# A change to a kernel

A Trainium2 kernel in raw Bass. Each change is traced through the code before it is run; then its result is given, and at the end why.

## The inputs

From the reference program:

~~~python
D_MODEL = 1024
BATCH = 1
SEQ = 128
DEPTH = 4
DEC_BATCH = 1
DEC_SEQ = 256
PAST_LEN = 128
GRID_W = 64
N_MIXERS = 3
N_GDN = (DEPTH + 2) // 3
N_GQA = (DEPTH + 1) // 3
N_MLA = DEPTH // 3
GDN_HEADS = 8
GDN_DK = 128
GDN_DV = 128
GDN_CONV = 5
GDN_CHUNK = 64
GDN_QKV = GDN_HEADS * (2 * GDN_DK + GDN_DV)
GDN_IN = GDN_QKV + GDN_HEADS * GDN_DV + 4 * GDN_HEADS
DT_MIN = 0.001
DT_MAX = 0.1
GQA_HEADS = 8
GQA_KV_HEADS = 2
GQA_GROUP = GQA_HEADS // GQA_KV_HEADS
GQA_HEAD_DIM = 128
GQA_IN = (GQA_HEADS + 2 * GQA_KV_HEADS) * GQA_HEAD_DIM
MLA_HEADS = 8
MLA_Q_LORA = 512
MLA_KV_LORA = 256
MLA_NOPE = 128
MLA_ROPE = 64
MLA_V = 128
MLA_IN = MLA_Q_LORA + MLA_KV_LORA + MLA_ROPE
N_EXPERTS = 16
N_GROUPS = 4
EXPERTS_PER_GROUP = N_EXPERTS // N_GROUPS
GROUP_SCORE_TOPK = 2
TOP_K = 2
D_EXPERT = 256
ROPE_THETA = 10000.0
Q_BLOCK = 128
ALPHA = (2 * DEPTH) ** 0.25
BETA_INIT = (8 * DEPTH) ** -0.25
NORM_EPS = 1e-6
kernel_name = "hybrid_flow_trunk_ctx_prefix_step"
~~~

The reference program's inputs, by name, type and shape:

~~~text
x_prompt: float32 [1, 128, 1024]
x_sample: float32 [1, 256, 1024]
state_gdn: float32 [1, 2, 2, 8, 128, 128]
cache_gqa_k: float32 [1, 1, 128, 2, 128]
cache_gqa_v: float32 [1, 1, 128, 2, 128]
cache_mla_ckv: float32 [1, 1, 128, 256]
cache_mla_krope: float32 [1, 1, 128, 64]
c: float32 [1, 1024]
c_ctx: float32 [1024]
w_ada: float32 [4, 1024, 6144]
b_ada: float32 [4, 6144]
ln_mix_g: float32 [4, 1024]
ln_mix_b: float32 [4, 1024]
ln_ffn_g: float32 [4, 1024]
ln_ffn_b: float32 [4, 1024]
gdn_w_in: float32 [2, 1024, 4128]
gdn_conv: float32 [2, 5, 3072]
gdn_a_log: float32 [2, 2, 8]
gdn_dt_bias: float32 [2, 2, 8]
gdn_norm_g: float32 [2, 128]
gdn_w_out: float32 [2, 1024, 1024]
gqa_w_in: float32 [1, 1024, 1536]
gqa_q_norm: float32 [1, 128]
gqa_k_norm: float32 [1, 128]
gqa_w_out: float32 [1, 1024, 1024]
mla_w_in: float32 [1, 1024, 832]
mla_q_norm: float32 [1, 512]
mla_kv_norm: float32 [1, 256]
mla_w_q_up: float32 [1, 512, 1536]
mla_w_kv_up: float32 [1, 256, 2048]
mla_w_out: float32 [1, 1024, 1024]
router_w: float32 [1024, 16]
router_b: float32 [16]
moe_w_gate: float32 [4, 16, 1024, 256]
moe_w_up: float32 [4, 16, 1024, 256]
moe_w_down: float32 [4, 16, 256, 1024]
~~~

## The kernel

This version passes the check below. Parts that the changes do not touch are left out, as marked.

~~~python
from collections import namedtuple
from contextlib import ExitStack
import numpy as np
import concourse.bass as bass
from concourse import mybir
F32 = mybir.dt.float32
F32R = mybir.dt.float32r
I32 = mybir.dt.int32
ALU = mybir.AluOpType
ACT = mybir.ActivationFunctionType
AX = mybir.AxisListType
P = 128
# ... lines 13 to 161 left out
CONST_COLS = 0
# ... lines 163 to 168 left out
PARAMS = {}
PARAM_COLS = 0
for _name, _n in [("cond", KT * 2), ("b_ada", DEPTH * 48), ("ln_g", DEPTH * 2 * KT), ("ln_b", DEPTH * 2 * KT),
# ... lines 172 to 174 left out
    PARAMS[_name] = (PARAM_COLS, _n)
    PARAM_COLS += _n
# ... lines 177 to 239 left out
        before = SCAN_STEPS.index((seg, k - 1)) if k else None
# ... lines 241 to 278 left out
def trunk(nc, I, O):
    unit_at, n_units = unit_plan()
    with ExitStack() as ctx:
# ... lines 282 to 285 left out
        def sems(names):
            return [sem(n) for n in names.split()]
# ... lines 288 to 290 left out
        con = sb("con", [P, CONST_COLS])
        par = sb("par", [P, PARAM_COLS])
# ... lines 293 to 304 left out
        def C(name, rows=P):
            o, n = CONSTS[name]
            return con[0:rows, o:o + n]
        def R(name):
            o, n = PARAMS[name]
            return par[:, o:o + n]
# ... lines 311 to 331 left out
        ln_g = R("ln_g").rearrange("p (l k) -> p l k", k=KT)
# ... lines 333 to 362 left out
        g_state = c(2, 2, P)
        g_y = c(2, P)
        g_v2 = c(2, 2, P)
        c = Carve()
        a_p = c(2, T)
        a_pt = c(2, 3, P)
        a_st = c(2, 4)
        a_tmp = c(2, LAT)
        shared = c.at
        q_qkv = c(12, T)
        q_sq = c(10, T)
        q_kall = c(2, NK)
        q_vall = c(2, NK // P, P)
        q_root = c(H * TT)
        c = Carve()
        c(shared)
        m_c = c(6, T)
        m_sq = c(6, T)
        m_kr = c(T)
        m_ckv = c(2, NK)
        m_krall = c(NK)
        m_qn = c(4, T)
        m_qr = c(2, T)
        m_kn = c(4, NK)
        m_v = c(2, NK // P, 2 * P)
        m_root = c(TT)
        e_yhi, e_ylo = sb("e_yhi", [P, D], F32R), sb("e_ylo", [P, D], F32R)
        e_put = sb("e_put", [P, 2, T], F32R)
        e_hidT = sb("e_hidT", [P, 2, 2, 2, P], F32R)
        e_hi, e_lo = sb("e_hi", [P, TT, D], F32R), sb("e_lo", [P, TT, D], F32R)
        e_pick = sb("e_pick", [P, TT, 2 * P], F32R)
        spare = bufh[:, :, :].rearrange("p k t -> p (k t)")
        e_sg, e_hid = (spare[:, o:o + 2 * DE].rearrange("p (b c) -> p b c", b=2) for o in (PIECE, PIECE + 2 * DE))
        e_hs = sb("e_hs", [P, 3, 2, KT, P], F32R)
        x_pick = e_hs[:, 2, 0, 0:TT, :]
        x_put = e_hs[:, 2, 1, 0:TT, :].rearrange("p a b -> p (a b)")
        e_whi, e_wlo = sb("e_whi", [P, SPLITS, PIECE], F32R), sb("e_wlo", [P, SPLITS, PIECE], F32R)
        e_cs = sb("e_cs", [P, 2, EPG])
        e_sidrow = lnt[:, 0, :]
        e_rs = sb("e_rs", [P, 2, TT * NE])
        rows = lnt[:, 1, :].rearrange("p (n e) -> p n e", n=8)
        e_rt = [rows[:, n, :] for n in range(8)] + [e_rs[:, n, :] for n in range(2)]
        e_sid = sb("e_sid", [P, 3, TT])
        e_cnt = sb("e_cnt", [P, NG])
        params_in, consts_in, x_in = sems("params_in consts_in x_in")
        ring_full = [sem(f"ring_full{i}") for i in range(RING)]
        ring_free = sem("ring_free")
        cond_ready, h_act, h_dve, ax_ready, mod_ready = sems("cond_ready h_act h_dve ax_ready mod_ready")
        (r_ready, mean_mm, mean_taken, mean_all, centred, squared, var_mm, var_taken, var_tok, dev_ready, root_ready,
         root_all, normed, gb_ready) = sems(
            "r_ready mean_mm mean_taken mean_all centred squared var_mm var_taken var_tok dev_ready root_ready "
            "root_all normed gb_ready")
        tile_mm, y_out = sems("tile_mm y_out")
        chain_v, chain_a, chain_p = sems("chain_v chain_a chain_p")
        (ab_mm, sp_in, ab_act, sp_ln, g_ready, cum_mm, cum_ready) = sems(
            "ab_mm sp_in ab_act sp_ln g_ready cum_mm cum_ready")
        pad_zero, s0_in, st_out = sems("pad_zero s0_in st_out")
        (raw_in, z_in, conv_done, silu_done, k_sq, nrm_mm, nrm_dev, qk_ready, k_tr, v_tr, kv_tok, kd_done, gram_mm,
         row_mm, row_masked, cum_taken, eq_done, decay_done, strict_done, n_done, w_done, nd_done, x1_done,
         qe_done) = sems(
            "raw_in z_in conv_done silu_done k_sq nrm_mm nrm_dev qk_ready k_tr v_tr kv_tok kd_done gram_mm "
            "row_mm row_masked cum_taken eq_done decay_done strict_done n_done w_done nd_done x1_done "
            "qe_done")
        inv_mm, inv_cp, inv_x = sems("inv_mm inv_cp inv_x")
        (ks_mm, y_done, vn_mm, v_done, st_mm, os_mm, s_done, o_sq, o_sum, o_nrm_mm, o_dev, head_done) = sems(
            "ks_mm y_done vn_mm v_done st_mm os_mm s_done o_sq o_sum o_nrm_mm o_dev head_done")
        (raw_ev, at_sq, at_nmm, at_dev, at_normed, rot_mm, rot_done, own_ready, vt_mm, vt_ev, cache_in, cache_out,
         up_mm, up_ev) = sems(
            "raw_ev at_sq at_nmm at_dev at_normed rot_mm rot_done own_ready vt_mm vt_ev cache_in cache_out "
            "up_mm up_ev")
        (sc_mm, max_done, exp_done, p_done, pt_mm, pt_ev, pv_mm, oh_ev) = sems(
            "sc_mm max_done exp_done p_done pt_mm pt_ev pv_mm oh_ev")
        (cs_mm, rt_part, rt_taken, rt_mm, score_ready, oh_ready, rk_mm, sid_ready, row2_mm, row2_ready, tk_mm, tk_hi, tk_lo,
         flags_ready, comb_ready) = sems(
            "cs_mm rt_part rt_taken rt_mm score_ready oh_ready rk_mm sid_ready row2_mm row2_ready tk_mm tk_hi tk_lo flags_ready comb_ready")
        def moe_sems(pre):
            names = "pick ga ga_ev whi wlo wfree sg hid tr thi tlo yhi ylo sc sc_ev".split()
            return dict(zip(names, sems(" ".join(pre + n for n in names))))
        F = moe_sems("f_")
        X = moe_sems("x_")
        x_w = sem("x_w")
        tiles_at, n_tiles = {}, 0
        for l, kind in enumerate(KINDS):
            tiles_at["in", l] = n_tiles
            n_tiles += {"gdn": 2 * H, "gqa": 6, "mla": 3}[kind]
            tiles_at["out", l] = n_tiles
            n_tiles += 4
        att_at = {1: 0, 2: H * TT}
        li_of = {0: 0, 3: 1}
        def unit(u):
# ... lines 453 to 458 left out
            else:
                eng.wait_ge(h_dve, (KT - H_ACT) * n + k - H_ACT + 1)
        def wait_all_h(eng, n):
            wait_h(eng, n, H_ACT - 1)
            wait_h(eng, n, KT - 1)
        def used(eng, u, shift=0):
            eng.wait_ge(ring_free, shift + (u + 1))
        def tile_done(eng, stage, l, n):
            if n % 2 == 0:
                eng.wait_ge(tile_mm, tiles_at[stage, l] + n // 2 + 1)
            else:
                used(eng, unit_at["mix" if stage == "in" else "out", l] + n // 2)
        def head_bank(n, m):
            return 5 if n == 0 and m % 2 else 6
        def head_unit(l, what, j, n):
            return unit_at["mix", l] + gdn_order(l).index((what, j, n))
        def mix_unit(l, what, j, x=0):
            return unit_at["mix", l] + load_offset(LOADS[KINDS[l]], what, j) + x
        def ada_place(stage, l, n, x):
            if stage == "mixer":
                return mix_unit(l, "ada", n, x)
            return unit_at[stage, l] + 2 * n + x
        def gqa_tile_done(eng, pos):
            if pos % 2 == 0:
                eng.wait_ge(tile_mm, tiles_at["in", 1] + pos // 2 + 1)
            else:
                used(eng, mix_unit(1, "w", pos // 2))
        def quarter(g):
            return slice(32 * g, 32 * g + 32)
        def upper(g):
            return slot(g % 2, 0, g // 2)[0]
        def slot(d, t, half):
            return (1 - d, both_tile(t, 1)) if half else (d, t)
        def lower_direction(r):
            return 0 if SCAN[r, 0].half == 0 else 1
        def chunk_rows(step):
            return slice(64 * step.half, 64 * step.half + 64)
        def weight_cell(r, step):
            return 4 * step.t + 2 * step.half + (0 if step is SCAN[r, 0] else 1)
        def chunk_pair(x, i, j):
            return x[:, i:j + 1:j - i, :]
# ... lines 500 to 506 stand in the diff
                sp.dma_start(unit(u)[:, 0:cols], src).then_inc(ring_full[u % RING], 16)
            def ada_stage(stage, l):
                for k in range(2 * dict(ADA_PLAN)[stage, l]):
                    load(I["w_ada"][2 * ADA_AT[stage, l] + k], unit_at[stage, l] + k)
# ... lines 511 to 520 stand in the diff
                    order = gdn_order(l)
# ... lines 522 to 527 stand in the diff
                        load(I["gdn_w_out"][4 * li_of[l] + k], uo + k)
                elif kind == "gqa":
                    for what, j in GQA_LOADS:
                        if what == "w":
                            load(I["gqa_w_in"][GQA_TILES[2 * j] // 2], mix_unit(l, "w", j))
                        else:
                            for x in range(2):
                                load(I["w_ada"][2 * (ADA_AT["mixer", l] + j) + x], mix_unit(l, "ada", j, x))
                    for k in range(4):
                        load(I["gqa_w_out"][k], uo + k)
                else:
                    for what, j in MLA_LOADS:
                        if what == "ada":
                            for x in range(2):
                                load(I["w_ada"][2 * (ADA_AT["mixer", l] + j) + x], mix_unit(l, "ada", j, x))
                        elif what == "in":
                            load(I["mla_w_in"][j], mix_unit(l, "in", j))
                        elif what == "kr":
                            load(I["mla_w_kr"], mix_unit(l, "kr", 0), KT * P)
                        elif what == "q":
                            load(I["mla_w_q_up"][j], mix_unit(l, "q", j), 3 * 4 * P)
                        else:
                            load(I["mla_w_kv_up"][j], mix_unit(l, "kv", j), 2 * 4 * P)
                    for k in range(4):
                        load(I["mla_w_out"][k], uo + k)
                if l < DEPTH - 1:
                    ada_stage("mid", l)
                u0 = unit_at["moe", l]
                for n, (j, e, part) in enumerate(MOE_UNITS):
                    load(I["moe"][l * NE + j * EPG + e, :, part * UNIT:(part + 1) * UNIT], u0 + n)
                if l < DEPTH - 1:
                    ada_stage("tail", l)
            wait_all_h(sp, 2 * DEPTH)
            sp.dma_start(O["y"], bufx[:, :, :]).then_inc(y_out, 16)
            sp.wait_ge(y_out, 16)
            sp.wait_ge(st_out, 16 * 2 * H)
            sp.wait_ge(cache_out, 16 * 4)
        @block.tensor
        def _(pe):
            mm = nc.tensor.matmul
            def ada_unit(q, u, x, bank=7):
                landed(pe, u)
# ... lines 570 to 628 left out
                    ada_pair(*stage, 0)
                column_sums(sqbuf, lambda k: pe.wait_ge(squared, 4 * n + k // 2 + 1)).then_inc(var_mm, 1)
                pe.wait_ge(var_taken, n + 1)
                for t in range(TT):
                    last = mm(ps[:, 2, 2 * t:2 * t + 2], lnt[:, 1, P * t:P * t + P], C("fold")[:, 0:2],
                              start=True, stop=True)
                last.then_inc(var_tok, 1)
                pe.wait_ge(root_ready, n + 1)
                for t in range(TT):
                    last = mm(ps[:, 6, P * t:P * t + P], lnr[:, 4 + t:5 + t].to_broadcast([P, P]), ident,
                              start=True, stop=True)
                last.then_inc(root_all, 1)
                if stage:
                    ada_pair(*stage, 1)
            def head_proj(l, n, m, k0=0, k1=KT):
                u = head_unit(l, "w", n, m // 2)
                nn = li_of[l] * H + n
                if k0 == 0:
                    landed(pe, u)
                    if m == 0:
                        pe.wait_ge(z_in, nn)
                    elif n:
                        pe.wait_ge(raw_in, nn * 3 + m)
                    elif m >= 2:
                        pe.wait_ge(raw_in, nn * 3 + m - 1)
                w = unit(u).rearrange("p (m k c) -> p m k c", m=2, k=KT)
                for kt in range(k0, k1):
                    last = mm(ps[:, head_bank(n, m), 0:T], w[:, m % 2, kt, :], bufh[:, kt, :],
                              start=(kt == 0), stop=(kt == KT - 1))
                if k1 == KT:
                    last.then_inc(tile_mm if m % 2 == 0 else ring_free, 1)
            def head_ada(l, h, pair):
                if l == 0:
                    for x in range(2):
                        ada_unit(ADA_AT["head", l] + 2 * h + pair, head_unit(l, "ada", h, 2 * pair + x), x)
            def gdn(l):
                li = li_of[l]
                for kt in range(KT):
                    wait_h(pe, 2 * l, kt)
                    g = kt % 4
                    last = mm(ps[32 * g:32 * g + 32, 4, 0:T], w_ab[:, li, kt, :], bufh[:, kt, :],
# ... lines 670 to 675 stand in the diff
                last.then_inc(ab_mm, 1)
                head_proj(l, 0, 0, 2, KT)
                pe.wait_ge(g_ready, li + 1)
                for what, mats in enumerate((("le0", "le1"), ("lt1", "lt0"))):
                    sums = ps[:, 3, 48 * what:48 * what + 48].rearrange("p (t c) -> p t c", t=TT)
                    for d in range(2):
                        last = mm(sums[:, :, 8 * d:8 * d + 8], C(mats[d]), g_all[:, 0, :, 8 * d:8 * d + 8],
                                  start=True, stop=True)
                last.then_inc(cum_mm, 1)
                head_proj(l, 0, 1, 0, 2)
                pe.wait_ge(cum_ready, 2 * (li + 1))
                decay_rows(l, 0, 0)
                decay_rows(l, 0, 1)
                head_proj(l, 0, 1, 2, 5)
                k_norm(l, 0)
                head_proj(l, 0, 1, 5, KT)
                head_proj(l, 0, 2)
                head_proj(l, 0, 3, 0, 2)
                gram(l, 0)
                head_proj(l, 0, 3, 2, 6)
                k_tokens(l, 0)
                head_proj(l, 0, 3, 6, KT)
                for h in range(H):
                    invert(l, h)
                    scan(l, h)
                early = OUT_EARLY
                out_part(l, early, 0, 3)
                o_norm(l, H - 1)
                out_part(l, early, 3, 7)
                out_part(l, early + 1, 0, 4)
                for t in range(early + 1):
                    out_part(l, t, 7, KT)
                out_part(l, early + 1, 4, KT)
                for t in range(early + 2, KT):
                    out_part(l, t, 0, KT)
            def decay_rows(l, n, d):
                nn = li_of[l] * H + n
                if d == 0:
                    if n:
                        pe.wait_ge(s_done, (nn - 1) * 10)
                elif nn:
# ... lines 717 to 1333 left out
                                pe.wait_ge(X["sc_ev"], n * KT + KT)
                                pe.nop()
                            with pe.Else():
                                pe.sem_inc(X["ga"], 5)
                                pe.sem_inc(X["tr"], EPG)
                                pe.sem_inc(X["wfree"], EPG * PIECES)
                                pe.sem_inc(X["sc"], KT)
                with pe.Else():
                    pe.sem_inc(X["ga"], BLOCKS * 5)
                    pe.sem_inc(X["tr"], BLOCKS * EPG)
                    pe.sem_inc(X["wfree"], BLOCKS * EPG * PIECES)
                    pe.sem_inc(X["sc"], BLOCKS * KT)
                for kind, j, e in MOE_STEPS:
                    n = NE * l + EPG * j + e
                    if kind == "G":
                        gather_piece(l, j, e)
                    elif kind == "W":
                        pair_weights(l, j, comb)
                    elif kind == "U":
                        if e == 0 and j % 2 == 0:
                            pe.wait_ge(F["ga_ev"], 16 * l + 8 * (j // 2) + 8)
                        for k in range(4):
                            p = MOE_PIECE_OF["U", j, e, k]
                            gate_up(F, MOE_PIECES * l + p, p, HS_OF[j], e, k)
                    elif kind == "T":
                        transpose_hidden(F, n, e % 2)
                    elif kind == "D":
                        pe.wait_ge(F["thi"], n + 1)
                        pe.wait_ge(F["tlo"], n + 1)
                        for k in range(2):
                            p = MOE_PIECE_OF["D", j, e, k]
                            down(F, MOE_PIECES * l + p, p, e, k)
                    else:
                        n = NG * l + j
                        if e == 0:
                            pe.wait_ge(F["ga_ev"], 16 * l + 16)
                        scatter_piece(F, n, e, e_put[:, j % 2, :], (6, 0, 1, 2) if j == NG - 1 else (5, 6),
                                      n * KT if n else None)
            for S in (F, X):
                pe.sem_inc(S["wfree"], SPLITS)
            pe.wait_ge(params_in, 16)
            pe.wait_ge(cond_ready, 1)
# ... lines 1376 to 1382 stand in the diff
                           ("mid", l) if l + 1 < DEPTH else None)
                moe(l)
                layer_norm(2 * l + 1, bufx, bufh, lambda k: pe.wait_ge(F["sc_ev"], KT * (NG * l + NG - 1) + k + 1),
                           ("tail", l) if l + 1 < DEPTH else None)
        @block.scalar
        def _(act):
            op = nc.scalar.activation
            a = Chain(act, chain_a)
            def copy(out, in_, **kw):
                return op(out, in_, ACT.Copy, **kw)
            def modulated(n, k, src):
                for seg, cols in enumerate((CTXS, LATS)):
                    last = op(bufh[:, k, cols], src[:, k, cols], ACT.Identity, scale=h_gb[:, n % 2, 0, k, seg:seg + 1],
                              bias=h_gb[:, n % 2, 1, k, seg:seg + 1])
                last.then_inc(h_act, 1)
            def first_modulated(k0, k1):
                for k in range(k0, k1):
                    for seg, cols in enumerate((CTXS, LATS)):
                        last = op(bufh[:, k, cols], bufx[:, k, cols], ACT.Identity, scale=mrow(0, 1, k, seg),
                                  bias=mrow(0, 0, k, seg))
                    last.then_inc(h_act, 1)
            def layer_norm(n, rbuf, sqbuf, stage=None):
                op(lnr[:, 7:8], C("eps"), ACT.Sqrt)
                act.wait_ge(mean_mm, n + 1)
                copy(lnt[:, 0, :], ps[:, 5, 0:T]).then_inc(mean_taken, 1)
                for q in range(4):
                    act.wait_ge(centred, 4 * n + q + 1)
                    op(sqbuf[:, 2 * q:2 * q + 2, :], rbuf[:, 2 * q:2 * q + 2, :], ACT.Square).then_inc(squared, 1)
                act.wait_ge(var_mm, n + 1)
                copy(lnt[:, 1, :], ps[:, 5, 0:T]).then_inc(var_taken, 1)
                act.wait_ge(var_tok, n + 1)
                sums = ps[:, 2, 0:2 * TT].rearrange("p (t c) -> p t c", t=TT)
                op(lnr[:, 0:TT], sums[:, :, 0], ACT.Sqrt, bias=C("eps")).then_inc(dev_ready, 1)
                if n % 2 == 0:
                    op(lnr[:, 7:8], C("eps"), ACT.Sigmoid)
                act.wait_ge(gb_ready, n + 1)
                for k in range(H_ACT):
                    act.wait_ge(normed, KT * n + k + 1)
                    if n + 1 < 2 * DEPTH:
                        modulated(n + 1, k, bufo)
                    else:
                        op(bufx[:, k, :], bufo[:, k, :], ACT.Identity, scale=ln_g[:, n, k:k + 1],
# ... lines 1425 to 1477 left out
            def state_in(l, n):
                hh = li_of[l] * H + n
                act.dma_start(g_state[:, 0, :, :], I["state"][hh]).then_inc(s0_in, 16)
# ... lines 1481 to 1661 left out
            def mla_up(l, p, k):
# ... lines 1663 to 1668 left out
                src, par = ps[:, 5 + k % 2, :], p % 2
                if k == 0:
                    done = copy(m_qn[:, 2 * par, :], src[:, 0:T])
                elif k == 1:
                    done = copy(m_qn[:, 2 * par + 1, :], src[:, 0:T])
                elif k == 2:
                    done = copy(m_qr[:, par, :], src[:, 0:T])
                elif k < 6:
                    done = copy(m_kn[:, 2 * par + k - 4, :], src)
                else:
                    done = copy(m_v[:, par, 2 * (k - 6):2 * (k - 6) + 2, :].rearrange("p t c -> p (t c)"), src)
# ... lines 1680 to 1744 left out
            def moe(l):
# ... lines 1746 to 1758 left out
                with act.If(crowded > 0):
                    with act.Fori(0, NG) as g:
                        for b in range(2):
                            n = g * 2 + (2 * NG * l + b)
                            more = act.value_load(flags[0:1, g, b:b + 1], min_val=0, max_val=1)
                            with act.If(more > 0):
                                gathered_block(n)
                                for e in range(EPG):
                                    before = n * (EPG * PIECES) + SPLITS
                                    for k in range(PIECES):
# ... lines 1769 to 1774 left out
                                        src = I["moe"][g * EPG + (NE * l + e), :, k * PIECE:(k + 1) * PIECE]
                                        act.dma_start(spare[:, 0:PIECE], src).then_inc(x_w, 16)
                                        act.wait_ge(x_w, (n * (EPG * PIECES) + (p + 1)) * 16)
                                        split_high(X, n * (EPG * PIECES) + p, p, spare[:, 0:PIECE])
                                y_high(X, n * (EPG * PIECES) + (SPLITS + EPG * PIECES))
                                act.wait_ge(X["sc_ev"], n * KT + KT)
                                copy(e_sg[:, 0, 0:1], C("eps"))
                            with act.Else():
                                act.sem_inc(X["ga_ev"], 4)
                                act.sem_inc(X["whi"], EPG * PIECES)
                                act.sem_inc(X["sg"], EPG)
                                act.sem_inc(X["thi"], EPG)
                                act.sem_inc(X["yhi"], 2)
                                act.sem_inc(x_w, 16 * EPG * PIECES)
                with act.Else():
                    act.sem_inc(X["ga_ev"], BLOCKS * 4)
                    act.sem_inc(X["whi"], BLOCKS * EPG * PIECES)
                    act.sem_inc(X["sg"], BLOCKS * EPG)
                    act.sem_inc(X["thi"], BLOCKS * EPG)
                    act.sem_inc(X["yhi"], 2 * BLOCKS)
                    act.sem_inc(x_w, BLOCKS * 16 * EPG * PIECES)
                u0 = unit_at["moe", l]
                for kind, j, e, p in MOE_FOLLOW:
                    n = NE * l + EPG * j + e
                    before = MOE_PIECES * l + SPLITS
                    if kind == "P":
                        u = u0 + p // 2
                        if p % 2 == 0:
                            landed(act, u)
                        split_high(F, MOE_PIECES * l + p, p, unit(u)[:, PIECE * (p % 2):PIECE * (p % 2) + PIECE])
                    elif kind == "g":
                        gathered_piece(l, j, e)
                    elif kind == "u":
                        gate_silu(F, before + MOE_PIECE_OF["U", j, e, 3] + 1, e)
                    elif kind == "t":
                        hidden_t(F, n, e)
                    elif kind == "y":
                        y_high(F, before + MOE_PIECE_OF["D", j, e, 1] + 1)
            act.wait_ge(params_in, 16)
            copies = [P, KT, 16, 2]
            op(silc[:, :, :].rearrange("p k (o s) -> p k o s", s=2), cond.rearrange("p k (o s) -> p k o s", o=1).to_broadcast(copies),
               ACT.Silu).then_inc(cond_ready, 1)
# ... lines 1817 to 1825 stand in the diff
                moe(l)
                layer_norm(2 * l + 1, bufx, bufh, ("tail", l) if l + 1 < DEPTH else None)
        @block.vector
        def _(dve):
            V = nc.vector
            v = Chain(dve, chain_v)
            tt_, ts_, stt = V.tensor_tensor, V.tensor_scalar, V.scalar_tensor_tensor
            def ada_add(q, u, n, bank=7):
                used(dve, u)
                if n:
                    dve.wait_ge(mod_ready, n)
                v.step(V.transpose(ada_row[:, :], ps[:, bank, 0:P]))
                v.wait()
                tt_(mod_pairs[:, q, :].rearrange("p (m s) -> p m s", s=2),
                    ada_row[:, :].rearrange("p (m c) -> p m c", m=4)[:, :, 0:2],
                    wide(b_pairs[:, 4 * q:4 * q + 4], 2), ALU.add).then_inc(mod_ready, 1)
            def stage_add(stage, l, n):
                q = ADA_AT[stage, l] + n
                ada_add(q, ada_place(stage, l, n, 1), q)
            def head_add(l, h, pair):
                q = ADA_AT["head", l] + 2 * h + pair
                ada_add(q, head_unit(l, "ada", h, 2 * pair + 1), q)
            def first_modulated():
                for k in range(H_ACT, KT):
                    for seg, cols in enumerate((CTXS, LATS)):
                        last = ts_(bufh[:, k, cols], bufx[:, k, cols], mrow(0, 1, k, seg), mrow(0, 0, k, seg),
                                   ALU.mult, ALU.add)
                    last.then_inc(h_dve, 1)
            def residual(l, src, rbuf, ready):
                dve.wait_ge(ax_ready, 2 * l + 1)
                for k in range(KT):
                    ready(k)
                    for seg, cols in enumerate((CTXS, LATS)):
                        last = stt(rbuf[:, k, cols], src(k)[:, cols], mrow(l, 2, k, seg), bufx[:, k, cols],
                                   ALU.mult, ALU.add)
                    last.then_inc(r_ready, 1)
            def layer_norm(n, rbuf, stage=None):
                dve.wait_ge(mean_all, n + 1)
                if n % 2 == 0:
                    dve.wait_ge(r_ready, KT * (n // 2 + 1))
                else:
                    dve.wait_ge(F["sc_ev"], KT * NG * (n // 2 + 1))
# ... lines 1868 to 1879 left out
                for k in range(H_ACT, KT):
# ... lines 1881 to 1886 left out
                    else:
                        last = ts_(bufx[:, k, :], bufo[:, k, :], ln_g[:, n, k:k + 1], ln_b[:, n, k:k + 1],
# ... lines 1889 to 2408 left out
                                dve.sem_inc(chain_v, v.n - before)
                                dve.sem_inc(X["pick"], 1)
                                dve.sem_inc(X["wlo"], EPG * PIECES)
                                dve.sem_inc(X["tlo"], EPG)
                                dve.sem_inc(X["hid"], EPG)
                                dve.sem_inc(X["ylo"], 2)
                                dve.sem_inc(X["sc_ev"], KT)
                    v.leave(NG)
                with dve.Else():
                    dve.sem_inc(chain_v, v.n - before_all[1])
                    dve.sem_inc(X["pick"], BLOCKS)
                    dve.sem_inc(X["wlo"], BLOCKS * EPG * PIECES)
                    dve.sem_inc(X["tlo"], BLOCKS * EPG)
                    dve.sem_inc(X["hid"], BLOCKS * EPG)
                    dve.sem_inc(X["ylo"], 2 * BLOCKS)
                    dve.sem_inc(X["sc_ev"], BLOCKS * KT)
                dve.wait_ge(X["sc_ev"], KT * BLOCKS * (l + 1))
                for kind, j, e, p in MOE_FOLLOW:
                    n = NE * l + EPG * j + e
                    if kind == "P":
                        w = unit(unit_at["moe", l] + p // 2)[:, PIECE * (p % 2):PIECE * (p % 2) + PIECE]
                        split_low(F, MOE_PIECES * l + p, p, w).then_inc(F["wlo"], 1)
                    elif kind == "w":
                        pair_weights(l, j)
                        if j == 0:
                            pick_pair(1)
                    elif kind == "u":
                        hidden(F, n, j % 2, e)
                    elif kind == "t":
                        hidden_low(F, n, e)
                    elif kind == "y":
                        y_low(F, NG * l + j)
                    elif kind == "s":
                        if e == 0 and l + j:
                            dve.wait_ge(F["sc_ev"], KT * (NG * l + j))
                        scattered(F, l, NG * l + j, e, (6, 0, 1, 2) if j == NG - 1 else (5, 6))
                        if e == 3 and j < 2:
                            put_back(j + 2)
            dve.wait_ge(params_in, 16)
            for s in (1, 4):
                rows = b_ada[:, :, KT * s:KT * s + 2 * KT]
                v.step(ts_(rows, rows, 1.0, None, ALU.add))
# ... lines 2451 to 2462 stand in the diff
                layer_norm(2 * l, bufh, ("mid", l) if l + 1 < DEPTH else None)
                moe(l)
                layer_norm(2 * l + 1, bufx, ("tail", l) if l + 1 < DEPTH else None)
        @block.gpsimd
        def _(pool):
            G = nc.gpsimd
            p = Chain(pool, chain_p)
            def scale_residual(n):
                if n == 0:
                    wait_all_h(pool, 0)
                    for k in range(KT):
# ... lines 2474 to 2480 stand in the diff
                                           x_gb[:, 1, KT * (n - 1) + k:KT * (n - 1) + k + 1], ALU.mult, ALU.add)
                last.then_inc(ax_ready, 1)
            def next_scales(n):
                l, which = (n + 1) // 2, (n + 1) % 2
                if l < DEPTH:
                    pool.wait_ge(mod_ready, l * (ADA_UNITS // 2) + (ADA_UNITS // 2 if which else 4))
                    if n >= 1:
                        wait_all_h(pool, n - 1)
                    gb = h_gb[:, (n + 1) % 2, :, :, :]
                    rows = mod[:, l, 3 * which * KT:3 * which * KT + 2 * KT, :].rearrange("p (s k) m -> p s k m", s=2)
                    G.tensor_tensor(gb[:, 0, :, :], rows[:, 1, :, :], wide(ln_g[:, n, :], 2), ALU.mult)
                    p.step(G.tensor_tensor(gb[:, 1, :, :], rows[:, 1, :, :], wide(ln_b[:, n, :], 2), ALU.mult))
                    p.wait()
                    G.tensor_tensor(gb[:, 1, :, :], gb[:, 1, :, :], rows[:, 0, :, :], ALU.add).then_inc(gb_ready, 1)
                else:
                    G.memset(h_gb[:, 0, 0, 0, 0:1], 0.0).then_inc(gb_ready, 1)
            def gdn(l):
                li = li_of[l]
                if l:
                    wait_all_h(pool, 2 * l)
                G.memset(g_w2, 0.0)
                G.memset(g_final, 0.0)
                G.memset(g_cin, 0.0).then_inc(pad_zero, 1)
                head_decays(l, 0)
                head_queries(l, 0)
                head_start(l, 0)
                if l == 0:
                    scale_residual(0)
                for n in range(1, H):
                    head_decays(l, n)
                    head_queries(l, n)
                    head_start(l, n)
                    output_sum(l, n - 1)
                output_sum(l, H - 1)
            def output_sum(l, h):
                hh = li_of[l] * H + h
                pool.wait_ge(o_sq, hh + 1)
                G.tensor_tensor(g_osq, g_osq, g_qsq[:, h % 2, :], ALU.add).then_inc(o_sum, 1)
            def head_decays(l, n):
                nn = li_of[l] * H + n
                pool.wait_ge(row_masked, nn * 2 + 2)
# ... lines 2522 to 2536 left out
                                           wide(g_all[:, 5, :, 8 * d + n], 64), ALU.mult)
                last.then_inc(strict_done, 1)
            def head_queries(l, n):
                nn = li_of[l] * H + n
                pool.wait_ge(silu_done, nn * 3 + 2)
                pool.wait_ge(eq_done, nn * 2 + 2)
                for d in range(2):
                    last = G.tensor_tensor(g_eq2[:, n % 2, d, :], g_eq2[:, n % 2, d, :], g_qkv2[:, n % 2, 0, :], ALU.mult)
                last.then_inc(qe_done, 1)
            def head_start(l, n):
                nn = li_of[l] * H + n
                if nn:
                    pool.wait_ge(inv_mm, nn * JOBS)
                    pool.wait_ge(inv_x, nn * X_STEPS)
                    pool.wait_ge(inv_cp, nn * COPIES)
                near, far, spare, x = (g_inv[name].rearrange("p d t c -> p (d t) c") for name in ("nd", "far", "pb", "x"))
                halves = g_n.rearrange("p d t (e c) -> p e (d t) c", e=2)
                pool.wait_ge(n_done, nn + 1)
                G.tensor_tensor(near, halves[:, 0, :, :], spread(C("near0"), 2 * TT), ALU.mult)
                p.step(G.tensor_tensor(spare, halves[:, 1, :, :], spread(C("near1"), 2 * TT), ALU.mult))
                p.wait()
                G.tensor_tensor(near, near, spare, ALU.add).then_inc(nd_done, 1)
                G.tensor_tensor(far, halves[:, 0, :, :], spread(C("far0"), 2 * TT), ALU.mult)
                p.step(G.tensor_tensor(x, halves[:, 1, :, :], spread(C("far1"), 2 * TT), ALU.mult))
                p.wait()
                G.tensor_tensor(far, far, x, ALU.add).then_inc(nd_done, 1)
                pool.wait_ge(nd_done, 2 * nn + 2)
                G.tensor_tensor(x, near, spread(C("cid"), 2 * TT), ALU.add).then_inc(x1_done, 1)
            def gqa(l):
                pool.dma_start(q_kall[:, :, P:P + PAST], I["cache_k"]).then_inc(cache_in, 16)
                pool.dma_start(q_vall[:, :, 1, :], I["cache_v"]).then_inc(cache_in, 16)
                pool.wait_ge(at_normed, 2)
                pool.wait_ge(raw_ev, 4)
                pool.dma_start(O["cache_k"], q_qkv[:, 8:10, CTXS]).then_inc(cache_out, 16)
                pool.dma_start(O["cache_v"], q_qkv[:, 10:12, CTXS]).then_inc(cache_out, 16)
                pool.wait_ge(cache_out, 16 * 2)
            def mla(l):
                pool.dma_start(m_ckv[:, :, P:P + PAST], I["cache_ckv"]).then_inc(cache_in, 16)
                for half in range(2):
                    pool.dma_start(m_krall[64 * half:64 * half + 64, P:P + PAST], I["cache_kr"]).then_inc(cache_in, 16)
                pool.wait_ge(at_normed, 6 + 2)
                pool.wait_ge(raw_ev, 12 + 3)
# ... lines 2579 to 2585 stand in the diff
            for l, kind in enumerate(KINDS):
                {"gdn": gdn, "gqa": gqa, "mla": mla}[kind](l)
                next_scales(2 * l)
                scale_residual(2 * l + 1)
                next_scales(2 * l + 1)
                if l + 1 < DEPTH:
                    scale_residual(2 * l + 2)
INPUTS = ["x", "state", "cache_k", "cache_v", "cache_ckv", "cache_kr", "params", "consts", "w_ada", "gdn_w_in",
          "gdn_w_out", "gqa_w_in", "gqa_w_out", "mla_w_in", "mla_w_kr", "mla_w_q_up", "mla_w_kv_up", "mla_w_out", "moe"]
OUTPUTS = {"y": (P, KT, T), "state": (2 * H, P, 2, P), "cache_k": (P, 2, P), "cache_v": (P, 2, P),
           "cache_ckv": (P, 2, P), "cache_kr": (P // 2, P)}
def layout(x_prompt, x_sample, state_gdn, cache_gqa_k, cache_gqa_v, cache_mla_ckv, cache_mla_krope,
           c, c_ctx, w_ada, b_ada, ln_mix_g, ln_mix_b, ln_ffn_g, ln_ffn_b,
           gdn_w_in, gdn_conv, gdn_a_log, gdn_dt_bias, gdn_norm_g, gdn_w_out,
           gqa_w_in, gqa_q_norm, gqa_k_norm, gqa_w_out,
           mla_w_in, mla_q_norm, mla_kv_norm, mla_w_q_up, mla_w_kv_up, mla_w_out,
           router_w, router_b, moe_w_gate, moe_w_up, moe_w_down):
    cc = np.ascontiguousarray
    def units(w, width=2 * P):
        w = w.reshape(-1, w.shape[-2] // P, P, w.shape[-1] // width, width // P, P)
        return cc(w.transpose(0, 3, 2, 4, 1, 5)).reshape(w.shape[0] * w.shape[3], P, -1)
    def feat(a):
        return a.reshape(-1, P).T
    x = np.concatenate([x_prompt[0], x_sample[0]], axis=0).T.reshape(KT, P, T).transpose(1, 0, 2)
    hd = H * P
    per_head = [gdn_w_in[:, :, o * hd:(o + 1) * hd].reshape(2, D, H, P) for o in (1, 0, 2, 3)]
    w_in = np.stack(per_head, axis=3).reshape(2, D, H * 4 * P)
    w_ab = gdn_w_in[:, :, 4 * hd:].reshape(2, KT, P, 32).transpose(2, 0, 1, 3).reshape(P, -1)
    taps = gdn_conv.reshape(2, TAPS, 3, H, P).transpose(4, 0, 3, 2, 1).reshape(P, -1)
    rows = lambda a: np.broadcast_to(a.reshape(1, -1), (P, a.size))
    ln = lambda m, f: feat(np.stack([m, f], axis=1))
    router = np.zeros((P, KT, 32), np.float32)
    router[:, :, :NE] = router_w.reshape(KT, P, NE).transpose(1, 0, 2)
    params = np.concatenate([
        np.stack([feat(c_ctx), feat(c[0])], axis=2).reshape(P, -1), feat(b_ada),
        ln(ln_mix_g, ln_ffn_g), ln(ln_mix_b, ln_ffn_b), taps, feat(gdn_norm_g), feat(gqa_q_norm), feat(gqa_k_norm),
        feat(mla_q_norm), feat(mla_kv_norm), router.reshape(P, -1),
        rows(router_b), rows(gdn_a_log), rows(gdn_dt_bias), w_ab], axis=1)
    gate = moe_w_gate.reshape(DEPTH * NE, KT, P, DE)
    up = moe_w_up.reshape(DEPTH * NE, KT, P, DE)
    gate_up = np.concatenate([gate, up], axis=3).transpose(0, 2, 1, 3).reshape(DEPTH * NE, P, -1)
    down = moe_w_down.reshape(DEPTH * NE, 2, P, D).transpose(0, 2, 1, 3).reshape(DEPTH * NE, P, -1)
# ... lines 2628 to 2635 left out
    return {
        "x": cc(x), "params": cc(params), "consts": const_table(),
# ... lines 2638 to 2663 left out
~~~

## The check

Each version is built for the chip and then run in the instruction-level simulator with its race detector on. The run must end, and the outputs must be finite and agree with the reference within bounds. A version can fail by a data race, a semaphore race, a deadlock, NaN or inf, wrong values, a read of memory that it has not written, or a refusal by the build. The simulator fills memory that was never written with NaN and refuses most reads of bytes that still belong to an earlier tile. The race detector takes semaphore waits and drains, with what follows from them, as order. Queue order serves between TensorE's matmuls and transposes, except in the row-tile case below; on another engine it does not order a compute instruction's write after an earlier compute instruction's read, whatever the distance. It also counts as data races, when nothing orders them, two engines on one PSUM bank and 32-partition quadrant, reads included; two matmuls from different row tiles of one tiling mode into one bank and quadrant; and two Pool instructions in which different Q7 cores both read or both write the same 16 partitions, the cores being counted from each operand's start partition. A wait on an engine's compute instruction covers its earlier compute instructions. Most reads of SBUF or PSUM bytes last written under another tensor's name are refused, padding included.

## Change 1, to the kernel above

~~~diff
--- before.py
+++ after.py
@@ -500,7 +500,8 @@
         block = ctx.enter_context(nc.Block())
         @block.sync
         def _(sp):
-            sp.dma_start(par[:, :], I["params"]).then_inc(params_in, 16)
+            first_params = PARAMS["ln_g"][0]
+            sp.dma_start(par[:, 0:first_params], I["params"][:, 0:first_params]).then_inc(params_in, 16)
             def load(src, u, cols=UNIT):
                 if u >= RING:
                     used(sp, u - RING)
@@ -511,10 +512,9 @@
             for n, pair in enumerate(START_PAIRS):
                 for x in range(2):
                     load(I["w_ada"][2 * pair + x], 2 * n + x)
-                if n == 0:
-                    sp.dma_start(con[:, :], I["consts"]).then_inc(consts_in, 16)
-                if n == 2:
+                if n == 1:
                     sp.dma_start(bufx[:, :, :], I["x"]).then_inc(x_in, 16)
+            sp.dma_start(par[:, first_params:PARAM_COLS], I["params"][:, first_params:PARAM_COLS]).then_inc(params_in, 16)
             for l, kind in enumerate(KINDS):
                 u0, uo = unit_at["mix", l], unit_at["out", l]
                 if kind == "gdn":
@@ -522,6 +522,8 @@
                     for n, (what, h, k) in enumerate(order):
                         if what == "w":
                             load(I["gdn_w_in"][li_of[l] * 2 * H + 2 * h + k], u0 + n)
+                            if l == 0 and n == 0:
+                                sp.dma_start(con[:, :], I["consts"]).then_inc(consts_in, 16)
                         else:
                             load(I["w_ada"][2 * ADA_AT["head", l] + 4 * h + k], u0 + n)
                     for k in range(4):
@@ -670,6 +672,7 @@
                               start=(kt < 4), stop=(kt >= 4))
                 last.then_inc(ab_mm, 1)
                 head_proj(l, 0, 0, 0, 2)
+                pe.wait_ge(consts_in, 16)
                 pe.wait_ge(ab_act, 2 * li + 1)
                 for t in range(TT):
                     last = mm(ps[:, 2, 32 * t:32 * t + 32], lnt[:, 0, P * t:P * t + P], C("fold_ab"), start=True, stop=True)
@@ -1376,7 +1379,7 @@
             for n in range(4):
                 for x in range(2):
                     ada_unit(n, 2 * n + x, x, START_BANKS[n % 2])
-            pe.wait_ge(consts_in, 16)
+            pe.wait_ge(params_in, 32)
             for l, kind in enumerate(KINDS):
                 {"gdn": gdn, "gqa": gqa, "mla": mla}[kind](l)
                 layer_norm(2 * l, bufh, bufo, lambda k: pe.wait_ge(r_ready, KT * l + k + 1),
@@ -1817,9 +1820,10 @@
             act.wait_ge(x_in, 16)
             act.wait_ge(mod_ready, 2)
             first_modulated(0, 4)
-            act.wait_ge(consts_in, 16)
             act.wait_ge(mod_ready, 4)
             first_modulated(4, H_ACT)
+            act.wait_ge(params_in, 32)
+            act.wait_ge(consts_in, 16)
             for l, kind in enumerate(KINDS):
                 {"gdn": gdn, "gqa": gqa, "mla": mla}[kind](l)
                 layer_norm(2 * l, bufh, bufo, ("mid", l) if l + 1 < DEPTH else None)
@@ -2451,12 +2455,13 @@
             v.wait()
             for n in range(4):
                 ada_add(START_PAIRS[n], 2 * n + 1, n, START_BANKS[n % 2])
-            dve.wait_ge(consts_in, 16)
             for l, kind in enumerate(KINDS):
                 if l == 0:
                     dve.wait_ge(x_in, 16)
                     dve.wait_ge(mod_ready, 4)
                     first_modulated()
+                    dve.wait_ge(params_in, 32)
+                    dve.wait_ge(consts_in, 16)
                 else:
                     dve.wait_ge(mod_ready, (l + 1) * (ADA_UNITS // 2))
                 {"gdn": gdn, "gqa": gqa, "mla": mla}[kind](l)
@@ -2474,7 +2479,6 @@
                         last = G.tensor_scalar(bufx[:, k, :], bufx[:, k, :], ALPHA, None, ALU.mult)
                     last.then_inc(ax_ready, 1)
                     return
-                wait_all_h(pool, n)
                 for k in range(KT):
                     pool.wait_ge(normed, KT * (n - 1) + k + 1)
                     last = G.tensor_scalar(bufx[:, k, :], bufo[:, k, :], x_gb[:, 0, KT * (n - 1) + k:KT * (n - 1) + k + 1],
@@ -2579,7 +2583,7 @@
                 pool.dma_start(O["cache_ckv"], m_c[:, 4:6, CTXS]).then_inc(cache_out, 16)
                 pool.dma_start(O["cache_kr"], m_kr[0:64, CTXS]).then_inc(cache_out, 16)
                 pool.wait_ge(cache_out, 16 * 4)
-            pool.wait_ge(params_in, 16)
+            pool.wait_ge(params_in, 32)
             for part, name in enumerate(("ln_g", "ln_b")):
                 p.step(G.tensor_scalar(x_gb[:, part, :], R(name), ALPHA, None, ALU.mult))
             p.wait()
~~~

### Trace

1. The hunks, in order.
   - SP: the first `params` DMA shrinks to `par[:, 0:first_params]`, incrementing `params_in` by 16.
   - SP: `x` moves from after pair 2 to after pair 1. The `consts` DMA leaves the start loop. A second `params` DMA covers the remaining columns, also incrementing `params_in` by 16.
   - SP, gdn loads: `consts` goes after the first "w" load when `l == 0 and n == 0`.
   - PE, gdn: `consts_in >= 16` is waited before the fold matmul.
   - PE, main: `consts_in` 16 becomes `params_in` 32.
   - ACT: `consts_in` moves below `first_modulated`, with `params_in` 32 added.
   - DVE: the same, inside `l == 0`.
   - Pool: `wait_all_h(pool, n)` leaves `scale_residual` for n >= 1.
   - Pool, main: `params_in` goes from 16 to 32.

2. Coverage of `par`. `PARAMS` starts with ("cond", 16), ("b_ada", 4*48 = 192), then "ln_g", so `first_params` = 16 + 192 = 208. The first DMA writes columns 0..207 and the second 208 to the end. They are disjoint and complete. Early readers are ACT's `cond` in the Silu and DVE's `b_ada` rows and `b_pairs`, all within 0..207. Pool's `R("ln_g")` and `R("ln_b")` lie above 208, and Pool waits for 32. PE's `w_ab` read in `gdn` follows its wait for 32. ACT and DVE wait for 32 before their mixers. With exact semaphore meaning, every printed reader has its bytes.

3. Do the waits at 16 have an exact meaning? Printed lines: PE `pe.wait_ge(params_in, 16)`, ACT `act.wait_ge(params_in, 16)` before the Silu, and DVE `dve.wait_ge(params_in, 16)` before `rows`. Before the change only one DMA incremented this semaphore. Now there are two, 16 each, both issued by SP. The Trainium skill's DMA page states that completion is not FIFO per issuing engine, that each increment arrives as up to 16 separate +1 writes, and that two DMAs in flight on one semaphore can make a wait pass before the first has landed. For example, 15 engines of the first plus one of the second read as 16. The remaining question is whether something holds the second DMA back until the waits at 16 have passed.

4. SP between the two DMAs: 8 loads with u = 0..7, each on its own `ring_full[u % RING]`, plus `x`. No `sp.wait_ge(params_in, 16)` is present. The only waits are `if u >= RING: used(sp, u - RING)`. RING's value is left out. With RING >= 8, SP waits for nothing and both DMAs are in flight together.
   - With a smaller RING, u = 7 waits for `ring_free >= 8 - RING`. That orders the second DMA after PE unit 0, thus after PE's wait and, through `cond_ready`, after ACT's.
   - DVE's wait is separate: `cond_ready` comes from ACT. DVE can appear in PE's chain only through `mod_ready`, when a start bank is reused. `START_BANKS[n % 2]` makes pair 2 (units 4 and 5) the first reuse, so `ring_free >= 5` is needed, meaning RING <= 3.
   - For RING of 4 or more, DVE's wait at 16 is unordered against the second DMA. One unit is 2048 fp32 = 8 KiB per partition, so a ring as short as 3 is not forced by size. With RING >= 8, where SP waits for nothing between the two DMAs, the race therefore stands.

5. Consequence of the race. DVE may take 16 as reached from a mixture, then add 1.0 to `b_ada` rows still being written. The detector's description of a wait that different increments can meet matches exactly. The waits for 32 need both full sums, so they are exact.

6. `consts`. Does a read come before its landing? PE's main now enters `gdn(0)` without consts. The first matmuls use `w_ab` and `bufh`, and `head_proj` uses the unit and `bufh`. The first `C(...)` is `C("fold_ab")`, after the new wait. ACT's and DVE's `C` uses come after their waits. Pool's `C("near0")` follows `n_done` and `row_masked`, whose chains pass through engines that waited. Lines 570 to 628 are left out; whether `ada_unit` reads a constant is not shown there.

7. Does SP reach the `consts` DMA? It is issued after unit u0's load, which may wait for `ring_free` from start units. Those units need `silc` and `mod_ready`, not consts. It also needs `gdn_order(0)[0]` to be a "w" entry. That function is left out, though PE's first ring use after the start units is `head_proj(l, 0, 0, ...)` on head 0's first w unit, which fits. No deadlock shows.

8. The removed `wait_all_h`. `scale_residual(n)` now waits only for `normed >= 8(n-1)+k+1` before writing `bufx[:, k]`. `modulated(n, k, bufo)` reads `bufo` and writes `bufh`, and Pool only reads `bufo`, so those do not conflict. For an even norm, `bufx` was last read by DVE's `residual`, earlier than `normed`. For an odd norm, `rbuf` is `bufx`: ACT's squares precede `squared`, then `var_mm`, `root_all` and `normed`. `next_scales` keeps its own `wait_all_h(pool, n - 1)` for `h_gb`.

9. Pool's later cache DMA in `gqa(1)` into `q_kall` loses the wait too. It still follows `normed` of norm 1, which follows the whole layer-0 mixer and MoE, so the shared carve region's compute readers are finished. This closes on the `normed` wait.

10. Weighing. The `bufx` and `consts` moves close on printed lines. The first fault met is at the start: the DVE wait at 16 on `params_in`, which can be met by increments from either DMA, as may the PE and ACT waits if RING >= 8. Values would usually still be right, so the forecast is a semaphore race rather than wrong values. The doubt left is RING.

Verdict before the run: it fails with a semaphore race (chance of passing: 22 in 100).

### Result

The version failed with a semaphore race.

~~~text
SemaphoreRace: SP (I-62) increments semaphore 100:params_in from 16 to 32 and is not ordered after DVE (I-25263)'s wait for it >= 16, which can be met by SP (I-52) (incremented it to 16) and also by this update: on hardware the wait may pass after either.
~~~

## Trying a fix

Steps 3 and 4 found this: SP (I-62), the second `params` DMA, takes `params_in` from 16 to 32 unordered after the wait for 16 of DVE (I-25263), which I-52 should meet. A repair needs separate counts; a semaphore of its own keeps both DMAs in flight.

~~~diff
--- before.py
+++ after.py
@@ -405,5 +405,5 @@
         e_sid = sb("e_sid", [P, 3, TT])
         e_cnt = sb("e_cnt", [P, NG])
-        params_in, consts_in, x_in = sems("params_in consts_in x_in")
+        params_in, rest_in, consts_in, x_in = sems("params_in rest_in consts_in x_in")
         ring_full = [sem(f"ring_full{i}") for i in range(RING)]
         ring_free = sem("ring_free")
@@ -515,5 +515,5 @@
                 if n == 1:
                     sp.dma_start(bufx[:, :, :], I["x"]).then_inc(x_in, 16)
-            sp.dma_start(par[:, first_params:PARAM_COLS], I["params"][:, first_params:PARAM_COLS]).then_inc(params_in, 16)
+            sp.dma_start(par[:, first_params:PARAM_COLS], I["params"][:, first_params:PARAM_COLS]).then_inc(rest_in, 16)
             for l, kind in enumerate(KINDS):
                 u0, uo = unit_at["mix", l], unit_at["out", l]
@@ -1380,5 +1380,5 @@
                 for x in range(2):
                     ada_unit(n, 2 * n + x, x, START_BANKS[n % 2])
-            pe.wait_ge(params_in, 32)
+            pe.wait_ge(rest_in, 16)
             for l, kind in enumerate(KINDS):
                 {"gdn": gdn, "gqa": gqa, "mla": mla}[kind](l)
@@ -1823,5 +1823,5 @@
             act.wait_ge(mod_ready, 4)
             first_modulated(4, H_ACT)
-            act.wait_ge(params_in, 32)
+            act.wait_ge(rest_in, 16)
             act.wait_ge(consts_in, 16)
             for l, kind in enumerate(KINDS):
@@ -2461,5 +2461,5 @@
                     dve.wait_ge(mod_ready, 4)
                     first_modulated()
-                    dve.wait_ge(params_in, 32)
+                    dve.wait_ge(rest_in, 16)
                     dve.wait_ge(consts_in, 16)
                 else:
@@ -2584,5 +2584,5 @@
                 pool.dma_start(O["cache_kr"], m_kr[0:64, CTXS]).then_inc(cache_out, 16)
                 pool.wait_ge(cache_out, 16 * 4)
-            pool.wait_ge(params_in, 32)
+            pool.wait_ge(rest_in, 16)
             for part, name in enumerate(("ln_g", "ln_b")):
                 p.step(G.tensor_scalar(x_gb[:, part, :], R(name), ALPHA, None, ALU.mult))
~~~

Each of `params_in` and `rest_in` now gets one increment of 16, so every wait for 16 names one DMA, and all four waits for 32 are moved. Pool's first reads, `ln_g` and `ln_b`, lie in the second piece. The new risk is one more semaphore: `params_in` is number 100 and roughly 150 names follow, close to 256. Left-out readers of constants, and the removed `wait_all_h`, could still show a hidden fault; a pass is more likely. Chance of passing: 84 in 100.

The patched version passed the check.

The run confirms that separate counts cure the race, and the build took the extra semaphore. They were not the only possible repair, as the try had it: a wait by SP for `params_in` at 16 before the second DMA would order its increment after the counted ones, but the two DMAs could then not be in flight together. The patched version was not run on a chip. The patch adds no order beyond what the change wanted: both `params` DMAs may still be in flight together, and nothing of the change is given up. All four waits for the second piece are moved, and the printed lines show no other place to mend. The semaphore total near 256 was an estimate, since `RING` is left out.

## Why change 1 failed

A wait for at least a count that DMAs fill has an exact meaning only if each increment that it did not count is ordered after the wait, or after the increments that it counted. The second DMA's increment was ordered after neither. Before the change one DMA filled all of `par` and alone incremented `params_in`, so 16 meant that everything had landed.

A chip is exposed too. The Trainium skill's DMA page says that a DMA posts its 16 as separate engine completions, and that two DMAs in flight on one semaphore let a wait pass before the first has fully landed; it reports stale partitions from this on trn2. This kernel was not run on a chip.

The trace in hindsight. The forecast before the first run was right. Steps 3 and 4 decided it. Step 4 rested on the left-out `RING`; the message settles that doubt, because it finds that DVE's wait can be met by either update. Steps 6 and 7 rested on left-out lines (`ada_unit`, `gdn_order`). Step 10 was therefore wrong to say that the `bufx` and `consts` moves close on printed lines; the vector engine's part of `layer_norm`, on which step 8 leans, is partly left out as well. The patched version keeps the moved `consts` and the dropped `wait_all_h`, so the check found no fault in those, though no run tested either alone.

To carry over. When one DMA is split into two that increment the same semaphore, look for any remaining wait at the first total and ask whether the second DMA is issued only after every such wait has passed, or only after the first DMA's full count has arrived. If neither holds, add one of these orders, give each piece its own semaphore, or make every such wait ask for the full total.
